# A change to a kernel

A Trainium2 kernel in Tile. Each change is traced through the code before it is run; then its result is given, and at the end why.

## The inputs

From the reference program:

~~~python
D_MODEL = 1024
BATCH = 1
SEQ = 128
DEPTH = 2
DEC_BATCH = 1
DEC_SEQ = 256
PAST_LEN = 128
GRID_W = 64
MLA_HEADS = 6
MLA_NOPE = 64
MLA_ROPE = 32
MLA_QK = MLA_NOPE + MLA_ROPE
MLA_V = 64
Q_LORA = 256
KV_LORA = 128
NA_HEADS = 6
NA_HD = 64
NA_KR = 8
NA_KW = 16
DF_HEADS = 4
DF_HD = 64
DF_QK = 32
MLA_W = MLA_HEADS * MLA_V
NA_W = NA_HEADS * NA_HD
DF_W = DF_HEADS * DF_HD
MIX_W = MLA_W + NA_W + DF_W
SPLIT_SIZES = (Q_LORA, KV_LORA, MLA_ROPE, NA_W, NA_W, NA_W, DF_W, DF_W, DF_W)
IN_COLS = Q_LORA + KV_LORA + MLA_ROPE + 3 * NA_W + 3 * DF_W
D_FF = -(-8 * D_MODEL // (3 * 256)) * 256
ROPE_BASE = 10000.0
EPS = 1e-6
Q_BLOCK = 128
NEG = -1e30
kernel_name = 'hybrid_mla_natten_diff_dit_step'
~~~

The reference program's inputs, by name, type and shape:

~~~text
x_prompt: float32 [1, 128, 1024]
x_sample: float32 [1, 256, 1024]
cache_mla_ckv: float32 [1, 2, 128, 128]
cache_mla_krope: float32 [1, 2, 128, 32]
cache_na_k: float32 [1, 2, 6, 128, 64]
cache_na_v: float32 [1, 2, 6, 128, 64]
cache_df_k: float32 [1, 2, 4, 128, 64]
cache_df_v: float32 [1, 2, 4, 128, 64]
c: float32 [1, 1024]
c_ctx: float32 [1024]
w_mod: float32 [2, 1024, 6144]
b_mod: float32 [2, 6144]
g_mix: float32 [2, 1024]
w_in: float32 [2, 1024, 2336]
g_qa: float32 [2, 256]
w_uq: float32 [2, 256, 576]
g_kva: float32 [2, 128]
w_ukv: float32 [2, 128, 768]
g_mla_q: float32 [2, 96]
g_mla_k: float32 [2, 96]
g_na_q: float32 [2, 64]
g_na_k: float32 [2, 64]
na_rpb: float32 [2, 6, 15, 31]
g_df_q: float32 [2, 32]
g_df_k: float32 [2, 32]
df_lq1: float32 [2, 32]
df_lk1: float32 [2, 32]
df_lq2: float32 [2, 32]
df_lk2: float32 [2, 32]
g_df_sub: float32 [2, 64]
w_out: float32 [2, 1024, 1024]
g_ffn: float32 [2, 1024]
w_gate: float32 [2, 1024, 2816]
w_up: float32 [2, 1024, 2816]
w_down: float32 [2, 2816, 1024]
~~~

## The kernel

This version passes the check below. Parts that the changes do not touch are left out, as marked.

~~~python
import math
from contextlib import ExitStack
import numpy as np
import concourse.bass as bass
import concourse.tile as tile
from concourse import mybir
from concourse._compat import with_exitstack
F32 = mybir.dt.float32
F32R = mybir.dt.float32r
AF = mybir.ActivationFunctionType
ALU = mybir.AluOpType
AX = mybir.AxisListType
P = 128
DM = 1024
KD = DM // P
NT = 384
NL = 256
# ... lines 18 to 23 left out
GRID_W = 64
CHUNKS = ((0, 416), (416, 384), (800, 384), (1184, 384), (1568, 512), (2080, 256))
PC_BMOD, PC_GMIX, PC_GFFN, PC_GQA, PC_GKVA, PC_NAQ, PC_NAK, PC_SUB, PC_MQ, PC_MK, PC_W = (
    0, 48, 56, 64, 66, 67, 68, 69, 70, 71, 72)
PR_MQ, PR_MK, PR_NAK, PR_DQ, PR_DK, PR_KVA, PR_L, PR_W = 0, 96, 192, 256, 288, 320, 448, 576
CA_CKV, CA_KR, CA_NAK, CA_NAV, CA_DFK, CA_DFV, CA_W = 0, 128, 160, 544, 928, 1184, 1440
KEY0 = {"P": 0, 0: 128, 1: 256, 2: 384}
@with_exitstack
def trunk(ctx: ExitStack, tc, xT_d, cv_d, pcol_d, prow_d, cache_d, dfk_d, rope_d, bias_d, ident_d,
          w_mod, w_in, w_uq, w_ukv, w_out, w_gate, w_up, w_down, yT_d, new_d):
    nc = tc.nc
    PSUM = bass.MemoryType.PSUM
    cst = ctx.enter_context(tc.tile_pool(name="cst", bufs=1))
    act = ctx.enter_context(tc.tile_pool(name="act", bufs=1))
    par = ctx.enter_context(tc.tile_pool(name="par", bufs=1))
    raw = ctx.enter_context(tc.tile_pool(name="raw", bufs=3))
    wsp = ctx.enter_context(tc.tile_pool(name="wsp", bufs=3))
    sm = ctx.enter_context(tc.tile_pool(name="sm", bufs=4))
    ps_m = ctx.enter_context(tc.tile_pool(name="ps_m", bufs=1, space=PSUM))
    cnt = [0]
    def nm(s):
        cnt[0] += 1
        return f"{s}_{cnt[0]}"
    def bank(pool, tag):
        return pool.tile([P, 512], F32, tag=tag, name=nm(tag))
    pools = {}
    def phase(name, **tags):
        if "es" in pools:
            pools["es"].close()
            pools.clear()
        pools["es"] = e = ExitStack()
        for t, n in tags.items():
            pools[t] = e.enter_context(tc.tile_pool(name=f"ps_{name}_{t}", bufs=n, space=PSUM))
    def acc(tag="a"):
        return bank(pools[tag], tag)
    def small(n):
        return sm.tile([P, 16], F32, tag="small", name=nm("small"), bufs=32)[:, :n]
    def tps():
        return bank(pools["t"], "t")
# ... lines 63 to 74 left out
    ident = cst.tile([P, P], F32, name="ident")
# ... lines 76 to 80 left out
    def load(src, shape):
        r = raw.tile([P, 2048], F32, tag="raw", name=nm("raw"))
        n = 1
        for s in shape:
            n *= s
        v = r[:, :n]
        if len(shape) == 2:
            v = v.rearrange("p (a b) -> p a b", a=shape[0])
        nc.sync.dma_start(v, src)
        return v
    def split(src, shape):
        a, b = shape
        hi = wsp.tile([P, 1024], F32R, tag="wh", name=nm("wh"))[:, :a * b].rearrange("p (a b) -> p a b", a=a)
        lo = wsp.tile([P, 1024], F32R, tag="wl", name=nm("wl"))[:, :a * b].rearrange("p (a b) -> p a b", a=a)
        nc.scalar.activation(hi, src, AF.Copy)
        nc.vector.tensor_tensor(lo, src, hi.bitcast(F32), op=ALU.subtract)
        return hi, lo
    w_order, w_ready, w_next = [], {}, [0]
    raws = {}
    def w_raw(key, src, shape):
        if key not in raws:
            raws[key] = load(src, shape)
# ... lines 103 to 113 stand in the diff
                        for sub, ww in ((0, w),) if w is not None else ((0, w_gate), (1, w_up)):
                            w_order.append(((name, l, mb + m, sub), (name, l, mb, sub),
                                            ww[l, :, mb * P:(mb + 2) * P].rearrange("(k p) c -> p k c", p=P), [KD, 256],
                                            slice(0, KD), slice(m * P, (m + 1) * P), (KD, P)))
            for m in range(KD):
                for kb in range(0, KF, 11):
# ... lines 120 to 123 left out
    def w_get(*key, ahead=2):
        want = next(i for i, o in enumerate(w_order) if o[0] == key)
        while w_next[0] <= min(want + ahead, len(w_order) - 1):
            k, rk, src, rs, ks, cs, shape = w_order[w_next[0]]
            r = w_raw(rk, src, rs)
            w_ready[k] = split(r[:, ks, cs], shape)
            w_next[0] += 1
        return w_ready.pop(key)
    def mm3(out, sh, sl, mh, ml, first, last):
        nc.tensor.matmul(out, sh, mh, start=first, stop=False)
        nc.tensor.matmul(out, sh, ml, start=False, stop=False)
        nc.tensor.matmul(out, sl, mh, start=False, stop=last)
    mods = [cst.tile([P, 48, 2], F32, name=f"mod{l}") for l in range(DEPTH)]
    aff = [cst.tile([P, 2, KD, 2], F32, name=f"aff{l}") for l in range(DEPTH)]
# ... lines 138 to 149 stand in the diff
                for i in range(2):
                    nc.sync.dma_start(t[:, i], w_mod[l, kb * P:(kb + 2) * P, cols[2 * i]:cols[2 * i] + 512].rearrange("(k p) c -> p k c", p=P))
                ws = [[t[:, g // 2, k, (g % 2) * n:(g % 2) * n + n] for g in range(4)] for k in range(2)]
            for k in range(kn):
                for g in range(4):
                    nc.tensor.matmul(pm[32 * g:32 * g + 32, :n], sv[:, kb + k, :], ws[k][g],
                                     start=(kb + k == 0), stop=(kb + k == KD - 1), tile_position=(0, 32 * g))
            yield
        ev = sm.tile([P, 512], F32, tag="mev", name=nm("mev"), bufs=1)
        nc.scalar.activation(ev[:, :n], pm[:, :n], AF.Copy)
        nb = n // P
        pt = tps().rearrange("p (b r) -> p b r", r=P)
        for b in range(nb):
            nc.tensor.transpose(pt[:, b, :], ev[:, b * P:(b + 1) * P], ident)
        for g in range(4):
            c0 = cols[g] // P
            nc.vector.tensor_tensor(
# ... lines 167 to 174 stand in the diff
    def mod_steps(n):
        while n > 0 and mod_q:
            try:
                next(mod_q[0])
                n -= 1
            except StopIteration:
                mod_q.pop(0)
    def mod_until(gen):
        while gen in mod_q:
            mod_steps(1)
    def mod_aff(l, i, k0, k1):
        c0, g0 = (8, PC_GMIX) if i == 0 else (32, PC_GFFN)
        nc.vector.scalar_tensor_tensor(
            aff[l][:, i, k0:k1], mods[l][:, c0 + k0:c0 + k1, :], 1.0,
            pcol[l][:, g0 + k0:g0 + k1].unsqueeze(2).to_broadcast([P, k1 - k0, 2]), op0=ALU.add, op1=ALU.mult)
    STREAMS = ((0, NL, 0), (NL, NT, 1))
    def norm_add(st, k):
        sq = sm.tile([P, NT], F32, tag="row", name=nm("sq"), bufs=6)
        nc.scalar.activation(sq, xT[:, k, :], AF.Square)
        if k == 0:
            st["acc"] = sq
        elif k < KD - 1:
# ... lines 197 to 209 stand in the diff
        nc.gpsimd.tensor_tensor(rs, ms, mhalf[:, :3], op=ALU.pow)
# ... lines 211 to 219 stand in the diff
            nc.vector.tensor_tensor(t, xT[:, k, :], bc, op=ALU.mult)
            for a, b, v in STREAMS:
                nc.vector.tensor_scalar(t[:, a:b], t[:, a:b], aff[l][:, 0, k, v:v + 1],
                                        mods[l][:, k, v:v + 1], op0=ALU.mult, op1=ALU.add)
            nc.scalar.activation(hh[:, k, :], t, AF.Copy)
            nc.vector.tensor_tensor(hl[:, k, :], t, hh[:, k, :].bitcast(F32), op=ALU.subtract)
# ... lines 226 to 240 left out
    def bc3(ap, n):
        return ap.unsqueeze(2).to_broadcast([P, ap.shape[1], n])
    def bcm(ap, n):
        return ap.unsqueeze(1).to_broadcast([P, n, ap.shape[1]])
# ... lines 245 to 251 left out
        nc.vector.tensor_tensor(out, out, tmp, op=ALU.add)
    w_plan()
    for l in range(DEPTH):
        pc = pcol[l]
        phase(f"in{l}", z=4, u=2, t=1)
        if l == 0:
            nst = {}
# ... lines 259 to 275 stand in the diff
        wk = es.enter_context(tc.tile_pool(name=f"wk{l}", bufs=2))
        def tok(n=576, dt=F32):
            return wk.tile([P, 576], dt, tag="tok", name=nm("tok"), bufs=6)[:, :n]
        def heads(ap, h):
            return ap.rearrange("p (h d) -> p h d", h=h)
# ... lines 281 to 295 stand in the diff
            g = prow[:, off:off + 32]
            nc.vector.tensor_tensor(tb[:, :, 0, :], rope[:, :, 0, :], bcm(g, 2), op=ALU.mult)
            t5, r5 = (v[:, :, 1, :].rearrange("p t (h s e) -> p t h s e", h=2, s=2) for v in (tb, rope))
            g4 = g.rearrange("p (h s e) -> p h s e", h=2, s=2)
            for s in range(2):
                nc.vector.tensor_tensor(t5[:, :, :, s, :], r5[:, :, :, s, :],
# ... lines 302 to 304 left out
        lp = sm.tile([P, 2, 32], F32, tag="lp", name=nm("lp"), bufs=1)
        lq = prow[:, PR_L:PR_L + 128].rearrange("p (a b c) -> p a b c", a=2, b=2)
        nc.vector.tensor_tensor(lp, lq[:, :, 0, :], lq[:, :, 1, :], op=ALU.mult)
        ls = small(2)
        nc.vector.tensor_reduce(ls, lp, axis=AX.X, op=ALU.add)
        le = small(2)
# ... lines 311 to 316 stand in the diff
        def pump(n):
# ... lines 318 to 327 stand in the diff
                    for k in range(2):
                        mm3(z[t][:, :n], hh[:, kb + k, s], hl[:, kb + k, s], wh[:, k, :], wl[:, k, :],
# ... lines 330 to 336 stand in the diff
        mskr = ws.tile([P, 4], F32, name=f"mskr{l}")
        nc.vector.tensor_copy(ckT[:, 0:P], cache[:, CA_CKV:CA_CKV + P])
        mla = [units(3, 96) for _ in range(2)]
        vm = ws.tile([P, 4, 6, 64], F32, name=f"vm{l}")
        def key_rope(i, src, tab):
            junk = wk.tile([P, 8, 32], F32, tag="rt", name=nm("rt"), bufs=3)
# ... lines 343 to 350 left out
        def done_a(t, z):
            ms = small(2)
            junk = tok()
            nc.scalar.activation(junk[:, 0:256], z[:, 0:256], AF.Square, scale=1.0 / 16, accum_out=ms[:, 0:1])
            nc.scalar.activation(junk[:, 256:384], z[:, 256:384], AF.Square, scale=128.0 ** -0.5, accum_out=ms[:, 1:2])
            rs = small(2)
# ... lines 357 to 367 left out
            def transposes():
                pt = tps()
                for j in range(3):
                    nc.tensor.transpose(pt[:, j * P:(j + 1) * P], n[:, j * P:(j + 1) * P], ident)
                for j in range(2):
                    nc.scalar.activation(cqT[:, j, t * P:(t + 1) * P], pt[:, j * P:(j + 1) * P], AF.Copy,
                                         scale=pc[:, PC_GQA + j:PC_GQA + j + 1])
                nc.scalar.activation(ckT[:, KEY0[t]:KEY0[t] + P], pt[:, 256:384], AF.Copy, scale=pc[:, PC_GKVA:PC_GKVA + 1])
            todo.append(transposes)
        def heads_T(which, n, c0, col):
            def half(j):
                pt = tps()[:96, :NT].rearrange("p (h t) -> p h t", h=3)
# ... lines 380 to 387 stand in the diff
            ms = small(6)
            for c in range(2):
                zq = acc("u")
                for k in range(2):
                    nc.tensor.matmul(zq[:, :288], cqT[:, k, s], wuq[:, k, c * 288:(c + 1) * 288], start=(k == 0), stop=(k == 1))
                junk = tok()
                nc.scalar.activation(junk[:, :288], zq[:, :288], AF.Square)
                nc.vector.tensor_reduce(ms[:, 3 * c:3 * c + 3], heads(junk[:, :288], 3), axis=AX.X, op=ALU.add)
                zz.append(zq)
# ... lines 397 to 412 stand in the diff
            zz = []
            ms = small(6)
            for c in range(2):
                zk = acc("u")
                nc.tensor.matmul(zk[:, :384], ckT[:, k0:k0 + P], wukv[:, c * 384:(c + 1) * 384], start=True, stop=True)
                zv = heads(zk[:, :384], 3)
                jv = heads(tok(192), 3)
                nc.scalar.activation(jv, zv[:, :, 0:64], AF.Square, scale=96.0 ** -0.5)
                nc.vector.tensor_reduce(ms[:, 3 * c:3 * c + 3], jv, axis=AX.X, op=ALU.add)
                nc.scalar.activation(vm[:, i, 3 * c:3 * c + 3, :], zv[:, :, 64:128], AF.Copy)
                zz.append(zv)
            rs = small(6)
            rsqrt(rs, ms, mskr[:, i:i + 1])
            n = heads(tok(), 6)
            for c in range(2):
# ... lines 428 to 440 stand in the diff
                nc.scalar.activation(junk, z[:, :384], AF.Square, scale=1.0 if which == 0 else 0.125)
                ms = small(6)
                nc.vector.tensor_reduce(ms, heads(junk, 6), axis=AX.X, op=ALU.add)
                rs = small(6)
                rsqrt(rs, ms, 64 * EPS if which == 0 else EPS)
                n = tok(384)
                nc.vector.tensor_tensor(heads(n, 6), heads(z[:, :384], 6), bc3(rs, 64), op=ALU.mult)
                if which == 1 and t == 2:
                    nk = tok(384)
                    nc.gpsimd.tensor_tensor(heads(nk, 6), heads(n, 6), bcm(prow[:, PR_NAK:PR_NAK + 64], 6), op=ALU.mult)
                    nc.gpsimd.dma_start(new_d[l, :, CA_NAK:CA_NAK + 384], nk)
                def transposes():
                    pt = tps()[:, :NT].rearrange("p (h t) -> p h t", h=3)
                    for j in range(3):
                        nc.tensor.transpose(pt[:, j, :], n[:, j * P:(j + 1) * P], ident)
                    if which == 0:
# ... lines 457 to 466 stand in the diff
                nc.gpsimd.dma_start(new_d[l, :, CA_NAV:CA_NAV + 384], vn[:, 3].rearrange("p h d -> p (h d)"))
        g1(3, done_nv, 2)
        dfo = []
        def done_d(t, z):
            if not dfo:
                pump(len(todo))
                dfo.append(ws.tile([P, 3, 16, 32], F32, tag="m2", name=nm("dfo")))
            junk = tok(512)
# ... lines 475 to 478 left out
            rs = small(16)
# ... lines 480 to 483 left out
            for i, (tb, off) in enumerate((("dq", PR_DQ), ("dk", PR_DK))):
                hs = slice(8 * i, 8 * i + 8)
                if t < 2:
                    tmp = wk.tile([P, 8, 32], F32, tag="rt", name=nm("rt"), bufs=3)
                    rot_into(dfo[0][:, t, hs, :], n[:, hs, :], 8, tabs[tb][:, t], tmp)
                else:
# ... lines 490 to 503 stand in the diff
        ol = act.tile([P, KD, NT], F32R, tag="hl", name=nm("ol"))
# ... lines 505 to 527 stand in the diff
            st = {}
            def lat(i, t):
                def s1():
                    if i == 0 and t == 0:
                        st["pT"] = [wk.tile([P, 3, NL], F32, tag="pT", name=nm("pT"), bufs=4) for _ in range(2)]
                        if biased:
                            st["bias"] = wk.tile([P, 2, 6, 64], F32, tag="bias", name=nm("bias"))
                            nc.sync.dma_start(st["bias"], bias_d[l, :, h0:h0 + 2])
                    ps = acc("s")[:, :NT]
                    nc.tensor.matmul(ps, qs[i][:, t * P:(t + 1) * P], ks[i][:, 0:NT], start=True, stop=True)
                    if biased:
# ... lines 539 to 547 stand in the diff
                return s1, s2, None
            def own():
                def s1():
                    maps = []
                    for i in range(2):
                        if biased or i == 0:
# ... lines 554 to 562 stand in the diff
                def s3():
                    po = acc("o")
                    for b in range(3):
                        for i in range(2):
                            nc.tensor.matmul(po[64 * i:64 * i + 64, 0:NL], v[:, b, h0 + i, :], st["pT"][i][:, b, :],
                                             start=(b == 0), stop=(b == 2), tile_position=(0, 64 * i))
# ... lines 569 to 579 left out
        def df_unit(h):
            qd, kd = dfu[h] = units(2, P, F32R)
# ... lines 582 to 584 left out
            nc.scalar.activation(kd[:, :, 0:P], kc, AF.Copy)
            nc.vector.tensor_tensor(kd[64:, :, 0:P], kc[64:], kd[64:, :, 0:P].bitcast(F32), op=ALU.subtract)
            def tile_T(t):
                src = dfo[0][:, t].rearrange("p (i a) d -> p i a d", i=2)[:, :, 2 * h:2 * h + 2, :]
                sts = []
                for i in range(2):
# ... lines 591 to 597 stand in the diff
                def second():
                    pt = tps().rearrange("p (i a t) -> p i a t", i=2, a=2)
                    for i in range(2):
                        for a in range(2):
                            w = sts[i][:, a, 1 - i:5 - i, :].rearrange("p s d -> p (s d)")
                            nc.tensor.matmul(pt[:, i, a, :], w, identr, start=True, stop=True)
# ... lines 604 to 613 left out
        def df_steps(h):
            st = {}
            def part(t):
                nk = NT if t < 2 else P
                nb = nk // P
                def s1():
                    qd, kd = dfu[h]
                    while ready[h]:
                        pump(1)
# ... lines 623 to 645 stand in the diff
                def s3():
# ... lines 647 to 656 stand in the diff
                    rsqrt(rs, ms, EPS)
                    if h % 2 == 0:
# ... lines 659 to 665 stand in the diff
                            kt = 6 + h // 2
                            nc.scalar.activation(oh[:, kt, :], pt, AF.Copy, scale=subg)
                            nc.vector.scalar_tensor_tensor(ol[:, kt, :], pt, subg, oh[:, kt, :].bitcast(F32),
                                                           op0=ALU.mult, op1=ALU.subtract)
                        todo.append(last)
# ... lines 671 to 673 left out
        def mla_pair(j):
            hs = [2 * j, 2 * j + 1]
# ... lines 676 to 679 left out
        at = {}
        for j in range(2):
            mla_pair(j)
        at[len(steps)] = 0
        mla_pair(2)
        at[len(steps)] = 1
        na_pair(0)
        df_steps(0)
        at[len(steps)] = 2
        na_pair(1)
        df_steps(1)
        at[len(steps)] = 3
# ... lines 692 to 698 stand in the diff
                df_unit(at[i])
            if i < len(steps):
                steps[i][0]()
            if 2 <= i < len(steps) + 2:
                steps[i - 2][1]()
# ... lines 704 to 727 stand in the diff
        sh2 = mods[l][:, 24:32, :]
        nc.scalar.activation(fh[:, :, NT:], sh2, AF.Copy)
        nc.vector.tensor_tensor(fl[:, :, NT:], sh2, fh[:, :, NT:].bitcast(F32), op=ALU.subtract)
# ... lines 731 to 736 stand in the diff
                wh, wl = w_get("gu", l, m, sub)
                po = acc()
# ... lines 739 to 761 stand in the diff
            for kb in (0, 6, 11, 17):
                wh, wl = w_get("down", l, m, kb)
                for k in range(6 if kb in (0, 11) else 5):
                    mm3(po[:, :NT], wh[:, k, :], wl[:, k, :], uh[:, kb + k, :], ul[:, kb + k, :],
                        kb + k == 0, kb + k == KF - 1)
# ... lines 767 to 780 stand in the diff
def _bias_index():
    p = np.arange(P)
    half, cq = p // GRID_W, p % GRID_W
    u = np.arange(6)
    ck = np.arange(GRID_W)
# ... lines 786 to 800 left out
def kernel(**inputs):
# ... lines 802 to 814 left out
    prow = np.concatenate([a["g_mla_q"], a["g_mla_k"], a["g_na_k"], a["g_df_q"], a["g_df_k"], a["g_kva"],
# ... lines 816 to 820 left out
    cache = np.concatenate([a["cache_mla_ckv"][0].transpose(0, 2, 1), a["cache_mla_krope"][0],
# ... lines 822 to 825 left out
    bias = rpb[:, :, _bias_index()].transpose(0, 2, 1, 3, 4)
# ... lines 827 to 838 left out
    for n, v in feeds.items():
        v = np.ascontiguousarray(v)
        arrays[f"in_{n}"] = v
        args.append(nc.dram_tensor(f"in_{n}", v.shape, mybir.dt.from_np(v.dtype), kind="ExternalInput").ap())
    for n, s in outs.items():
        args.append(nc.dram_tensor(f"out_{n}", s, F32, kind="ExternalOutput").ap())
# ... lines 845 to 856 left out
~~~

## The check

Each version is built for the chip and then run in the instruction-level simulator with its race detector on. The run must end, and the outputs must be finite and agree with the reference within bounds. A version can fail by a data race, a semaphore race, a deadlock, NaN or inf, wrong values, a read of memory that it has not written, or a refusal by the build. The simulator fills memory that was never written with NaN and refuses most reads of bytes that still belong to an earlier tile. Tile gives a tile its slot at its first write; tiles of one tag take their slots in the order in which the code first writes them, while other ready work may be reordered; a deadlock over slots is found when the kernel is built.

## Change 1, to the kernel above

~~~diff
--- before.py
+++ after.py
@@ -103,11 +103,13 @@
         return raws[key]
     def w_plan():
         for l in range(DEPTH):
-            for c0, n in CHUNKS:
-                for kb in range(0, KD, 2):
-                    w_order.append((("in", l, c0, kb), ("in", l, c0, kb // 4),
-                                    w_in[l, kb // 4 * 512:(kb // 4 + 1) * 512, c0:c0 + n].rearrange("(k p) c -> p k c", p=P), [4, n],
-                                    slice(kb % 4, kb % 4 + 2), slice(0, n), (2, n)))
+            blocks = [(c0, n, kb) for c0, n in CHUNKS for kb in range(0, KD, 2)]
+            if l == 0:
+                blocks[2:6] = blocks[4:6] + blocks[2:4]
+            for c0, n, kb in blocks:
+                w_order.append((("in", l, c0, kb), ("in", l, c0, kb // 4),
+                                w_in[l, kb // 4 * 512:(kb // 4 + 1) * 512, c0:c0 + n].rearrange("(k p) c -> p k c", p=P), [4, n],
+                                slice(kb % 4, kb % 4 + 2), slice(0, n), (2, n)))
             for name, w, nt in (("out", w_out, KD), ("gu", None, KF)):
                 for mb in range(0, nt, 2):
                     for m in range(2):
@@ -138,12 +140,12 @@
     pcol = [cst.tile([P, PC_W], F32, name=f"pcol{l}") for l in range(DEPTH)]
     for l in range(DEPTH):
         nc.gpsimd.dma_start(pcol[l], pcol_d[l])
-    def mod_set(l, cols, n):
+    def mod_set(l, cols, n, pre=()):
         pm = bank(ps_m, "m")
         kn = 512 // n
         for kb in range(0, KD, kn):
             if kn == 1:
-                w = load(w_mod[l, kb * P:(kb + 1) * P, cols[0]:cols[0] + 2048], [2048])
+                w = pre[kb] if kb < len(pre) else load(mod_rows(l, kb, cols[0]), [2048])
                 ws = [[w[:, g * n:(g + 1) * n] for g in range(4)]]
             else:
                 t = raw.tile([P, 2, 2, 512], F32, tag="raw", name=nm("raw"))
@@ -167,8 +169,10 @@
                 mods[l][:, c0:c0 + nb, :], pt[:, :nb, 32 * g:32 * g + 2],
                 pcol[l][:, PC_BMOD + c0:PC_BMOD + c0 + nb].unsqueeze(2).to_broadcast([P, nb, 2]), op=ALU.add)
     mod_q = []
-    def mod_full(l, q):
-        yield from mod_set(l, [q * 2048 + g * 512 for g in range(4)], 512)
+    def mod_rows(l, kb, c0):
+        return w_mod[l, kb * P:(kb + 1) * P, c0:c0 + 2048]
+    def mod_full(l, q, pre=()):
+        yield from mod_set(l, [q * 2048 + g * 512 for g in range(4)], 512, pre)
         if q != 1:
             mod_aff(l, q // 2, 0, KD)
         yield
@@ -197,13 +201,12 @@
             nc.vector.tensor_tensor(st["acc"], st["acc"], sq, op=ALU.add)
         else:
             st["last"] = sq
-    def norm_rstd(st, tag, fill=lambda n: None):
+    def norm_rstd(st, tag):
         pm = acc(tag)
         for i, sq in enumerate((st["acc"], st["last"])):
             for t in range(3):
                 nc.tensor.matmul(pm[:, t:t + 1], sq[:, t * P:(t + 1) * P], ones[:, 0:1],
                                  start=(i == 0 and t == 0), stop=(i == 1 and t == 2))
-            fill(1)
         ms = small(3)
         nc.vector.tensor_scalar(ms, pm[:, :3], 1.0 / DM, EPS, op0=ALU.mult, op1=ALU.add)
         rs = small(3)
@@ -211,9 +214,10 @@
         dg = sm.tile([P, 3, P], F32, tag="row", name=nm("dg"), bufs=6)
         for t in range(3):
             nc.vector.tensor_scalar(dg[:, t, :], ident, rs[:, t:t + 1], None, op0=ALU.mult)
+        yield
         bc = acc(tag)
         nc.tensor.matmul(bc[:, :NT], ones, dg, start=True, stop=True)
-        return bc[:, :NT]
+        yield bc[:, :NT]
     def norm_apply(l, bc, hh, hl, k0, k1):
         for k in range(k0, k1):
             t = sm.tile([P, NT], F32, tag="row", name=nm("nt"), bufs=6)
@@ -259,17 +263,29 @@
             for k in range(KD):
                 norm_add(nst, k)
             bc1s = sm.tile([P, NT], F32, tag="row", name="bc1s", bufs=6)
-            nc.scalar.activation(bc1s, norm_rstd(nst, "u"), AF.Copy)
+            nc.scalar.activation(bc1s, list(norm_rstd(nst, "u"))[1], AF.Copy)
             hh = act.tile([P, KD, NT], F32R, tag="hh", name=nm("hh"))
             hl = act.tile([P, KD, NT], F32R, tag="hl", name=nm("hl"))
+            z0 = {}
             for h in range(2):
                 for _ in mod_set(0, [h * 512, h * 512 + 256, 1024 + h * 512, 1024 + h * 512 + 256], 256):
                     pass
                 mod_aff(0, 0, 4 * h, 4 * h + 4)
                 norm_apply(0, bc1s, hh, hl, 4 * h, 4 * h + 4)
-            mod_gens = {}
+                if h == 0:
+                    for ci in range(2):
+                        c0, n = CHUNKS[ci]
+                        z0[ci] = [acc("z" if ci == 0 or t == 0 else "u") for t in range(3)]
+                        for kb in (0, 2):
+                            wh, wl = w_get("in", 0, c0, kb, ahead=1 if (ci, kb) < (1, 2) else 0)
+                            for t in range(3):
+                                for k in range(2):
+                                    s = slice(t * P, (t + 1) * P)
+                                    mm3(z0[ci][t][:, :n], hh[:, kb + k, s], hl[:, kb + k, s], wh[:, k, :], wl[:, k, :],
+                                        kb + k == 0, False)
+            mod_gens, early = {}, []
             for key in ((0, 1), (0, 2), (1, 0), (1, 1), (1, 2)):
-                mod_gens[key] = mod_full(*key)
+                mod_gens[key] = mod_full(*key, pre=early if key == (1, 1) else ())
                 mod_q.append(mod_gens[key])
         es = ExitStack()
         ws = es.enter_context(tc.tile_pool(name=f"ws{l}", bufs=1))
@@ -281,15 +297,16 @@
         def units(h, dims, dt=F32):
             return (ws.tile([P, 3, NT], dt, tag="qu", name=nm("qu"), bufs=3)[:dims, :h, :],
                     ws.tile([P, 3, 512], dt, tag="ku", name=nm("ku"), bufs=3)[:dims, :h, :])
+        dma = nc.sync if l == 0 else nc.gpsimd
         cache = ws.tile([P, 160], F32, name=f"cache{l}")
-        nc.gpsimd.dma_start(cache, cache_d[l, :, 0:160])
+        dma.dma_start(cache, cache_d[l, :, 0:160])
         prow = par.tile([P, PR_W], F32, tag="prow", name=nm("prow"))
         nc.gpsimd.dma_start(prow, prow_d[l:l + 1, :].to_broadcast([P, PR_W]))
         wuq = ws.tile([P, 2, 576], F32, tag="m1", name=nm("wuq"))
-        nc.gpsimd.dma_start(wuq, w_uq[l].rearrange("(k p) c -> p k c", p=P))
+        dma.dma_start(wuq, w_uq[l].rearrange("(k p) c -> p k c", p=P))
         m2 = ws.tile([P, 1536], F32, tag="m2", name=nm("m2"))
         wukv = m2[:, 768:]
-        nc.gpsimd.dma_start(wukv, w_ukv[l])
+        dma.dma_start(wukv, w_ukv[l])
         tabs = {}
         for name, off in (("mq", PR_MQ + 64), ("mk", PR_MK + 64), ("dq", PR_DQ), ("dk", PR_DK)):
             tb = par.tile([P, 2, 2, 32], F32, tag="tab" + name, name=nm("tab"))
@@ -311,6 +328,8 @@
         nc.scalar.activation(le, ls, AF.Exp)
         lam = par.tile([P, 1], F32, tag="lam", name=nm("lam"))
         nc.vector.tensor_scalar(lam, le[:, 0:1], le[:, 1:2], lam_init, op0=ALU.subtract, op1=ALU.add)
+        nlam = par.tile([P, 1], F32, tag="nlam", name=nm("nlam"))
+        nc.vector.tensor_scalar(nlam, lam, -1.0, None, op0=ALU.mult)
         subg = par.tile([P, 1], F32, tag="subg", name=nm("subg"))
         nc.vector.tensor_scalar(subg, pc[:, PC_SUB:PC_SUB + 1], 1.0 - lam_init, None, op0=ALU.mult)
         todo = []
@@ -318,10 +337,12 @@
             for _ in range(n):
                 if todo:
                     todo.pop(0)()
-        def g1(ci, done, n_pump):
+        slot = [0]
+        def g1(ci, done, every, most=100):
             c0, n = CHUNKS[ci]
-            z = [acc("z") for _ in range(3)]
-            for kb in range(0, KD, 2):
+            begun = l == 0 and ci < 2
+            z = z0[ci] if begun else [acc("z") for _ in range(3)]
+            for kb in range(4 if begun else 0, KD, 2):
                 wh, wl = w_get("in", l, c0, kb)
                 for t in range(3):
                     s = slice(t * P, (t + 1) * P)
@@ -330,7 +351,10 @@
                             kb + k == 0, kb + k == KD - 1)
                     if kb == KD - 2:
                         done(t, z[t])
-                pump(n_pump)
+                    slot[0] += 1
+                    if slot[0] % every == 0 and most:
+                        pump(1)
+                        most -= 1
         cqT = m2[:, :768].rearrange("p (k t) -> p k t", k=2)
         ckT = ws.tile([P, 512], F32, name=f"ckT{l}")
         krt = ws.tile([P, 4, 32], F32, name=f"krt{l}")
@@ -380,8 +404,7 @@
                 for h in range(3):
                     nc.tensor.transpose(pt[:, h, :], n[:, 3 * j + h, :], ident)
                 nc.scalar.activation(mla[j][which][:, :, c0:c0 + P], pt, AF.Copy, scale=col[:96, :])
-            todo.append(lambda: half(0))
-            todo.append(lambda: half(1))
+            todo[1:1] = [lambda: half(0), lambda: half(1)]
         def up_q(t):
             s = slice(t * P, (t + 1) * P)
             zz = []
@@ -397,16 +420,17 @@
             rs = small(6)
             rsqrt(rs, ms, 96 * EPS)
             n = heads(tok(), 6)
+            tail = n[:, :, 64:96]
+            tmp, tmp2 = (wk.tile([P, 8, 32], F32, tag="rt", name=nm("rt"), bufs=3)[:, :6, :] for _ in range(2))
             for c in range(2):
-                nc.vector.tensor_tensor(n[:, 3 * c:3 * c + 3, :], heads(zz[c][:, :288], 3), bc3(rs[:, 3 * c:3 * c + 3], 96), op=ALU.mult)
-            tail = n[:, :, 64:96]
+                hs = slice(3 * c, 3 * c + 3)
+                zv = heads(zz[c][:, :288], 3)
+                nc.vector.tensor_tensor(n[:, hs, 0:64], zv[:, :, 0:64], bc3(rs[:, hs], 64), op=ALU.mult)
+                nc.vector.tensor_tensor(tmp2[:, hs, :], zv[:, :, 64:96], bc3(rs[:, hs], 32), op=ALU.mult)
             if t < 2:
-                tmp = wk.tile([P, 8, 32], F32, tag="rt", name=nm("rt"), bufs=3)[:, :6, :]
-                tmp2 = wk.tile([P, 8, 32], F32, tag="rt", name=nm("rt"), bufs=3)[:, :6, :]
-                nc.gpsimd.tensor_copy(tmp2, tail)
                 rot_into(tail, tmp2, 6, tabs["mq"][:, t], tmp)
             else:
-                nc.vector.tensor_tensor(tail, tail, bcm(prow[:, PR_MQ + 64:PR_MQ + 96], 6), op=ALU.mult)
+                nc.vector.tensor_tensor(tail, tmp2, bcm(prow[:, PR_MQ + 64:PR_MQ + 96], 6), op=ALU.mult)
             heads_T(0, n, t * P, pc[:, PC_MQ:PC_MQ + 1])
         def up_kv(i):
             k0 = KEY0["P"] if i == 0 else KEY0[i - 1]
@@ -428,13 +452,13 @@
                 nc.vector.tensor_tensor(n[:, 3 * c:3 * c + 3, 0:64], zz[c][:, :, 0:64], bc3(rs[:, 3 * c:3 * c + 3], 64), op=ALU.mult)
             nc.vector.tensor_tensor(n[:, :, 64:96], bcm(krt[:, i, :], 6), bc3(rs, 32), op=ALU.mult)
             heads_T(1, n, k0, pc[:, PC_MK:PC_MK + 1])
-        g1(0, done_a, 0)
-        todo += [lambda: up_kv(0), lambda: up_q(0), lambda: up_kv(1), lambda: up_q(1), lambda: up_kv(2),
-                 lambda: up_q(2), lambda: up_kv(3)]
+        g1(0, done_a, 100)
+        for f, i in ((up_kv, 0), (up_q, 0), (up_kv, 1), (up_q, 1), (up_kv, 2), (up_q, 2), (up_kv, 3)):
+            todo += [lambda f=f, i=i: f(i), lambda: None]
         qTn, kTn = units(3, P)
         vn = ws.tile([P, 4, 6, 64], F32, name=f"vn{l}")
-        nc.gpsimd.dma_start(kTn[:, :, 0:P], cache_d[l, :, CA_NAK:CA_NAK + 384].rearrange("p (a b) -> p a b", a=3))
-        nc.gpsimd.dma_start(vn[:, 0].rearrange("p h d -> p (h d)"), cache_d[l, :, CA_NAV:CA_NAV + 384])
+        dma.dma_start(kTn[:, :, 0:P], cache_d[l, :, CA_NAK:CA_NAK + 384].rearrange("p (a b) -> p a b", a=3))
+        dma.dma_start(vn[:, 0].rearrange("p h d -> p (h d)"), cache_d[l, :, CA_NAV:CA_NAV + 384])
         def done_n(which):
             def done(t, z):
                 junk = tok(384)
@@ -457,10 +481,10 @@
                         nc.scalar.activation(qTn[:, :, t * P:(t + 1) * P], pt, AF.Copy, scale=pc[:, PC_NAQ:PC_NAQ + 1])
                     else:
                         nc.scalar.activation(kTn[:, :, KEY0[t]:KEY0[t] + P], pt, AF.Copy, scale=pc[:, PC_NAK:PC_NAK + 1])
-                todo.append(transposes)
+                todo.insert(min(t + 1, len(todo)), transposes)
             return done
-        g1(1, done_n(0), 1)
-        g1(2, done_n(1), 1)
+        g1(1, done_n(0), 1 if l == 0 else 2, 3 if l == 0 else 100)
+        g1(2, done_n(1), 2)
         def done_nv(t, z):
             nc.scalar.activation(vn[:, 1 + t].rearrange("p h d -> p (h d)"), z[:, :384], AF.Copy)
             if t == 2:
@@ -490,14 +514,14 @@
                     nc.vector.tensor_tensor(dfo[0][:, t, hs, :], n[:, hs, :], bcm(prow[:, off:off + 32], 8), op=ALU.mult)
             if t == 2:
                 nc.gpsimd.dma_start(new_d[l, :, CA_DFK:CA_DFK + 256], dfo[0][:, t, 8:16, :].rearrange("p h d -> p (h d)"))
-        g1(4, done_d, 2)
+        g1(4, done_d, 1)
         vd = ws.tile([P, 4, 4, 64], F32, tag="m1", name=nm("vd"))
         nc.gpsimd.dma_start(vd[:, 0].rearrange("p h d -> p (h d)"), cache_d[l, :, CA_DFV - 256:CA_DFV])
         def done_dv(t, z):
             nc.scalar.activation(vd[:, 1 + t].rearrange("p h d -> p (h d)"), z[:, :256], AF.Copy)
             if t == 2:
                 nc.gpsimd.dma_start(new_d[l, :, CA_DFV:CA_DFV + 256], vd[:, 3].rearrange("p h d -> p (h d)"))
-        g1(5, done_dv, 2)
+        g1(5, done_dv, 1)
         pump(len(todo))
         phase(f"at{l}", s=3, o=2, t=2)
         oh = act.tile([P, KD, NT], F32R, tag="hh", name=nm("oh"))
@@ -505,23 +529,25 @@
         def softmax(maps):
             n = sum(ps.shape[1] for ps in maps)
             nk = maps[0].shape[2]
-            mx = small(n)
-            e = wk.tile([P, NT], F32, tag="e", name=nm("e"), bufs=5)[:, :n * nk].rearrange("p (n k) -> p n k", n=n)
-            su = small(n)
-            i = 0
+            mx, su, r = small(n), small(n), small(n)
+            es_ = []
             for ps in maps:
+                i = len(es_)
                 nc.vector.tensor_reduce(mx[:, i:i + ps.shape[1]], ps, axis=AX.X, op=ALU.max, negate=True)
+                if nk == NT or i == 0:
+                    e = wk.tile([P, NT], F32, tag="e", name=nm("e"), bufs=5)
                 for j in range(ps.shape[1]):
-                    nc.scalar.activation(e[:, i, :], ps[:, j, :], AF.Exp, bias=mx[:, i:i + 1], accum_out=su[:, i:i + 1])
-                    i += 1
-            r = small(n)
+                    i = len(es_)
+                    es_.append(e if nk == NT else e[:, i * nk:(i + 1) * nk])
+                    nc.scalar.activation(es_[i], ps[:, j, :], AF.Exp, bias=mx[:, i:i + 1], accum_out=su[:, i:i + 1])
             nc.vector.reciprocal(r, su)
-            return e, r
+            return es_, su, r
         def blocks_T(e):
-            n = e.shape[1] // P
-            pt = tps()[:, :n * P].rearrange("p (b t) -> p b t", t=P)
-            for b in range(n):
-                nc.tensor.transpose(pt[:, b, :], e[:, b * P:(b + 1) * P], ident)
+            if not isinstance(e, list):
+                e = [e[:, b:b + P] for b in range(0, e.shape[1], P)]
+            pt = tps()[:, :len(e) * P].rearrange("p (b t) -> p b t", t=P)
+            for b, x in enumerate(e):
+                nc.tensor.transpose(pt[:, b, :], x, ident)
             return pt
         steps = []
         def pair_steps(kt, qs, ks, v, h0, biased):
@@ -539,9 +565,11 @@
                         u0 = 2 - 2 * t
                         nc.vector.tensor_tensor(ps[:, P:NT], ps[:, P:NT],
                                                 st["bias"][:, i, u0:u0 + 4, :].rearrange("p u c -> p (u c)"), op=ALU.add)
-                    e, r = softmax([ps.unsqueeze(1)])
-                    e = e[:, 0, :]
-                    nc.vector.tensor_scalar(e, e, r, None, op0=ALU.mult)
+                    (e,), _, r = softmax([ps.unsqueeze(1)])
+                    if t == 1:
+                        nc.gpsimd.tensor_tensor(e, e, r.to_broadcast([P, NT]), op=ALU.mult)
+                    else:
+                        nc.vector.tensor_scalar(e, e, r, None, op0=ALU.mult)
                     st[i, t] = e
                 def s2():
                     nc.scalar.activation(st["pT"][i][:, :, t * P:(t + 1) * P], blocks_T(st[i, t]), AF.Copy)
@@ -554,9 +582,9 @@
                             ps = acc("s")[:, :NL].rearrange("p (n k) -> p n k", n=2)
                             maps.append(ps[:, 0:1, :] if biased else ps)
                         nc.tensor.matmul(ps[:, 0 if biased else i, :], qs[i][:, NL:NT], ks[i][:, NT:512], start=True, stop=True)
-                    e, r = softmax(maps)
-                    nc.vector.tensor_tensor(e, e, bc3(r, P), op=ALU.mult)
-                    st["own"] = e.rearrange("p n k -> p (n k)")
+                    st["own"], _, r = softmax(maps)
+                    for i, e in enumerate(st["own"]):
+                        nc.vector.tensor_scalar(e, e, r[:, i:i + 1], None, op0=ALU.mult)
                 def s2():
                     st["pTc"] = wk.tile([P, 2, P], F32, tag="pTc", name=nm("pTc"))
                     nc.scalar.activation(st["pTc"], blocks_T(st["own"]), AF.Copy)
@@ -591,7 +619,7 @@
                     st = tok(320, F32R).rearrange("p (a s d) -> p a s d", a=2, s=5)
                     sb = src[:, i].unsqueeze(2).to_broadcast([P, 2, 2, 32])
                     nc.scalar.activation(st[:, :, 0:2, :], sb, AF.Copy)
-                    nc.vector.tensor_tensor(st[:, :, 2:4, :], sb, st[:, :, 0:2, :].bitcast(F32), op=ALU.subtract)
+                    nc.gpsimd.tensor_tensor(st[:, :, 2:4, :], sb, st[:, :, 0:2, :].bitcast(F32), op=ALU.subtract)
                     if i == 0:
                         nc.scalar.activation(st[:, :, 4, :], src[:, 0], AF.Copy)
                     sts.append(st)
@@ -623,23 +651,18 @@
                     if t == 0:
                         st["o"] = acc("o")[:, :192]
                     kr = slice(0, NT) if t < 2 else slice(NT, 512)
-                    ee = []
-                    if t < 2:
-                        for a in range(2):
-                            ps = acc("s")[:, :NT]
-                            nc.tensor.matmul(ps, qd[:, a, t * P:(t + 1) * P], kd[:, a, kr], start=True, stop=True)
-                            e, r = softmax([ps.unsqueeze(1)])
-                            ee.append((e[:, 0, :], r))
-                    else:
-                        ps = acc("s")[:, :NL].rearrange("p (n k) -> p n k", n=2)
-                        for a in range(2):
-                            nc.tensor.matmul(ps[:, a, :], qd[:, a, t * P:(t + 1) * P], kd[:, a, kr], start=True, stop=True)
-                        e, r = softmax([ps])
-                        ee = [(e[:, a, :], r[:, a:a + 1]) for a in range(2)]
-                    (e1, r1), (e2, r2) = ee
-                    nc.vector.tensor_scalar(e2, e2, r2, lam, op0=ALU.mult, op1=ALU.mult)
-                    nc.vector.scalar_tensor_tensor(e1, e1, r1, e2, op0=ALU.mult, op1=ALU.subtract)
+                    maps = []
+                    for a in range(2):
+                        if t < 2 or a == 0:
+                            ps = acc("s")[:, :NT if t < 2 else NL].rearrange("p (n k) -> p n k", k=nk)
+                            maps.append(ps)
+                        nc.tensor.matmul(ps[:, a if t == 2 else 0, :], qd[:, a, t * P:(t + 1) * P], kd[:, a, kr], start=True, stop=True)
+                    (e1, e2), su, r = softmax(maps)
+                    c = small(1)
+                    nc.vector.scalar_tensor_tensor(c, su[:, 0:1], nlam, r[:, 1:2], op0=ALU.mult, op1=ALU.mult)
+                    nc.vector.scalar_tensor_tensor(e1, e2, c, e1, op0=ALU.mult, op1=ALU.add)
                     st[t] = e1
+                    st["r", t] = r[:, 0:1]
                 def s2():
                     st["p", t] = wk.tile([P, 3, NL], F32, tag="pT", name=nm("pTd"), bufs=4)[:, :nb, :P]
                     nc.scalar.activation(st["p", t], blocks_T(st[t]), AF.Copy)
@@ -647,10 +670,13 @@
                     for b in range(nb):
                         nc.tensor.matmul(st["o"][:, t * 64:(t + 1) * 64], st["p", t][:, b, :], vd[:, b if t < 2 else 3, h, :],
                                          start=(b == 0), stop=(b == nb - 1))
+                    if t == 0:
+                        st["n"] = tok(192)
+                    nc.scalar.activation(st["n"][:, t * 64:(t + 1) * 64], st["o"][:, t * 64:(t + 1) * 64], AF.Copy, scale=st["r", t])
                     if t < 2:
                         return
                     junk = tok(192)
-                    nc.scalar.activation(junk, st["o"], AF.Square, scale=0.125)
+                    nc.scalar.activation(junk, st["n"], AF.Square, scale=0.125)
                     ms = small(3)
                     nc.vector.tensor_reduce(ms, heads(junk, 3), axis=AX.X, op=ALU.add)
                     rs = small(3)
@@ -659,7 +685,7 @@
                         outs[h // 2] = wk.tile([P, NT], F32, tag="e", name=nm("dn"), bufs=5)
                     n = outs[h // 2]
                     nc.vector.tensor_tensor(n.rearrange("p (t i d) -> p t i d", t=3, i=2)[:, :, h % 2, :],
-                                            heads(st["o"], 3), bc3(rs, 64), op=ALU.mult)
+                                            heads(st["n"], 3), bc3(rs, 64), op=ALU.mult)
                     if h % 2 == 1:
                         def last():
                             pt = blocks_T(n).rearrange("p b t -> p (b t)")
@@ -692,7 +718,15 @@
         na_pair(2)
         df_steps(2)
         df_steps(3)
-        n_mod = 27 if l == 0 else 12
+        n_mod = 18 if l == 0 else 15
+        head_start = {}
+        def out_part(m, po, k0, k1):
+            if m not in head_start:
+                head_start[m] = (po, w_get("out", l, m, 0, ahead=1))
+            po, (wh, wl) = head_start[m]
+            for k in range(k0, k1):
+                mm3(po[:, :NT], wh[:, k, :], wl[:, k, :], oh[:, k, :], ol[:, k, :], k == 0, k == KD - 1)
+            return po
         due = 0
         for i in range(len(steps) + 3):
             if i in at:
@@ -704,24 +738,27 @@
             pump(1)
             if 3 <= i and steps[i - 3][2]:
                 steps[i - 3][2]()
-            while due < n_mod * (i + 1) // len(steps):
+            while due < n_mod * (i + 3) // len(steps):
                 mod_steps(1)
                 due += 1
+            if i == len(steps) - 1:
+                mod_until(mod_gens[(l, 1)])
+                mod_until(mod_gens[(l, 2)])
+            if i == len(steps):
+                out_part(0, bank(ps_m, "m"), 0, 7)
+            if i == len(steps) + 1:
+                out_part(1, acc("o"), 0, 7)
         pump(len(todo))
-        mod_until(mod_gens[(l, 1)])
-        mod_until(mod_gens[(l, 2)])
         es.close()
-        phase(f"ff{l}", a=6, t=1)
         es = ExitStack()
         ff = es.enter_context(tc.tile_pool(name=f"ff{l}", bufs=1))
         fh = ff.tile([P, KD, NT + 2], F32R, name=f"fh{l}")
         fl = ff.tile([P, KD, NT + 2], F32R, name=f"fl{l}")
         nst = {}
         for m in range(KD):
-            wh, wl = w_get("out", l, m, 0)
-            po = acc()
-            for k in range(KD):
-                mm3(po[:, :NT], wh[:, k, :], wl[:, k, :], oh[:, k, :], ol[:, k, :], k == 0, k == KD - 1)
+            if m == 2:
+                phase(f"ff{l}", a=6, t=1)
+            po = out_part(m, None, 7, KD) if m < 2 else out_part(m, acc(), 0, KD)
             gated(l, m, po, 16)
             gain_split(l, m, fh, fl)
             norm_add(nst, m)
@@ -731,6 +768,7 @@
         rb = ff.tile([P, NT], F32, name=f"rb{l}")
         uh = ff.tile([P, KF, NT], F32R, name=f"uh{l}")
         ul = ff.tile([P, KF, NT], F32R, name=f"ul{l}")
+        waiting = []
         for m in range(KF):
             pos = []
             for sub in range(2):
@@ -739,23 +777,32 @@
                 for k in range(KD):
                     mm3(po[:, :NT + 2], wh[:, k, :], wl[:, k, :], fh[:, k, :], fl[:, k, :], k == 0, k == KD - 1)
                 pos.append(po)
+            waiting.append((m, pos))
             if m == 0:
-                nc.scalar.activation(rb, norm_rstd(nst, "a"), AF.Copy)
-            pp = []
-            for po in pos:
-                sc = small(2)
-                nc.vector.tensor_copy(sc, po[:, NT:NT + 2])
-                t = sm.tile([P, NT], F32, tag="row", name=nm("gt"), bufs=6)
-                nc.vector.tensor_tensor(t, po[:, :NT], rb, op=ALU.mult)
-                pp.append((t, sc))
-            (g, gs), (u, us) = pp
-            for a, b, v in STREAMS:
-                nc.scalar.activation(g[:, a:b], g[:, a:b], AF.Silu, bias=gs[:, v:v + 1])
-                nc.vector.scalar_tensor_tensor(u[:, a:b], u[:, a:b], us[:, v:v + 1], g[:, a:b], op0=ALU.add, op1=ALU.mult)
-            nc.scalar.activation(uh[:, m, :], u, AF.Copy)
-            nc.vector.tensor_tensor(ul[:, m, :], u, uh[:, m, :].bitcast(F32), op=ALU.subtract)
+                rstd = norm_rstd(nst, "a")
+                next(rstd)
+                continue
+            if m == 1:
+                nc.scalar.activation(rb, next(rstd), AF.Copy)
+            for mm, pos in waiting:
+                pp = []
+                for po in pos:
+                    sc = small(2)
+                    nc.vector.tensor_copy(sc, po[:, NT:NT + 2])
+                    t = sm.tile([P, NT], F32, tag="row", name=nm("gt"), bufs=6)
+                    nc.vector.tensor_tensor(t, po[:, :NT], rb, op=ALU.mult)
+                    pp.append((t, sc))
+                (g, gs), (u, us) = pp
+                for a, b, v in STREAMS:
+                    nc.scalar.activation(g[:, a:b], g[:, a:b], AF.Silu, bias=gs[:, v:v + 1])
+                    nc.vector.scalar_tensor_tensor(u[:, a:b], u[:, a:b], us[:, v:v + 1], g[:, a:b], op0=ALU.add, op1=ALU.mult)
+                nc.scalar.activation(uh[:, mm, :], u, AF.Copy)
+                nc.vector.tensor_tensor(ul[:, mm, :], u, uh[:, mm, :].bitcast(F32), op=ALU.subtract)
+            waiting = []
         if l + 1 < DEPTH:
-            mod_until(mod_gens[(l + 1, 0)])
+            for i in range(2):
+                early.append(act.tile([P, 2048], F32, tag=("hh", "hl")[i], name=nm("early")))
+                nc.gpsimd.dma_start(early[i], mod_rows(l + 1, i, 2048))
         nst = {}
         for m in range(KD):
             po = acc()
@@ -767,14 +814,20 @@
             gated(l, m, po, 40)
             if l + 1 < DEPTH:
                 norm_add(nst, m)
+                if m < 7:
+                    mod_steps(1 if m < 5 else 2)
             else:
                 nc.gpsimd.dma_start(yT_d[:, m, :], xT[:, m, :])
         if l + 1 < DEPTH:
+            assert mod_gens[(l + 1, 0)] not in mod_q[1:]
+            mod_steps(1)
+            rstd = norm_rstd(nst, "a")
+            next(rstd)
+            mod_steps(1)
+            bc = next(rstd)
+            mod_steps(1)
             hh = act.tile([P, KD, NT], F32R, tag="hh", name=nm("hh"))
             hl = act.tile([P, KD, NT], F32R, tag="hl", name=nm("hl"))
-            mod_steps(2)
-            bc = norm_rstd(nst, "a", mod_steps)
-            mod_steps(2)
             norm_apply(l + 1, bc, hh, hl, 0, KD)
         es.close()
     phase("end")
~~~

### Trace

1. The diff, hunk by hunk.
- `w_plan`: permutes layer 0's first eight "in" blocks; touches tags raw, wh, wl.
- `mod_set` / `mod_rows` / `mod_full`: `pre` tiles may replace raw loads.
- `norm_rstd`: becomes a generator with two yields.
- Layer 0 start: `z0` holds 4 "z" and 2 "u" banks across the second `mod_set`.
- DMA queue choice for cache, wuq, wukv, kTn, vn; new `nlam`.
- `g1`: starts at kb 4 if begun; pumps by `slot`, `every`, `most`.
- `heads_T`, `up_q`, todo order: insertions, no-ops, tags rt and tok.
- `softmax`, `blocks_T`, `lat`, `own`, `df_steps`: lists of e tiles; normalisation deferred to `st["n"]` (tag tok).
- Attention loop: `n_mod` 18/15, `i + 3`, `mod_until` moved, `out_part` in an "m" bank and an "o" bank.
- ff: phase opens at m == 2; `waiting`; `early` in tags hh/hl; mod steps inside the down loop.

2. Weight order. `blocks[2:6] = blocks[4:6] + blocks[2:4]` gives c0k0, c0k2, c1k0, c1k2, c0k4, c0k6, c1k4, c1k6. The `w_get` calls have ahead 1, 1, 1, 0, so they split indices 0-1, 2, 3, none. Both half raws are then fully used before `mod_set` for h = 1 loads its own. `g1(0)` asks for index 4, prefetching to 6: three wh tiles in three slots. The order matches use.

3. Do the `u` banks held by `z0[1]` block `up_kv` or `up_q`? `g1(0, done_a, 100)` makes 6 slots and never pumps. `done_a` has three visible appends of `transposes`. `g1(1, done_n(0), 1, 3)` pumps at kb 4 for t = 0, 1, 2, which takes exactly those three; then `most` is 0. `done_n` reads z[1] and z[2] at kb 6 before any later pump. Closed on the printed lines by `if slot[0] % every == 0 and most`; lines in `done_a` left out could only matter if they also appended.

4. `heads_T`: when `up_kv(0)` is popped, `todo[0]` is its no-op, so the halves land behind it and ahead of `up_q(0)`. In `up_q`, `tmp2` is fully written by the two c trips (heads 0-2, 3-5) before `rot_into` or the t == 2 multiply reads it. The lambdas bind f and i by default arguments. Each PSUM multiply has one PSUM tensor input, which the Trainium skill's PSUM page permits for VectorE.

5. Softmax. For `lat`, one map [P,1,384] gives one e tile. For `own`, nk = 128, e is allocated at i = 0 and cut at 0 and 128. For df t < 2 two tiles, for t = 2 one. The new weights: c = su1·(-lam)·r2, e1 + c·e2, then times r1 on the output; this equals e1·r1 - lam·e2·r2. The scale `st["r", t]` is [P,1] and the rows of `st["o"]` are queries, so the axis is right. The GpSimd multiply in `lat` at t == 1 uses SBUF only.

6. Mod stepping. `mod_full` with n = 512 has kn = 1: `mod_set` yields after each of kb 0..7, and the ninth `next` does the evacuation and stops at the last `yield`. A tenth `next` raises StopIteration. So a generator is 9 steps, and after 18 steps (0,2) sits at its final yield, still in `mod_q`.

7. The attention loop in layer 0. If each of the six pairs gives 4 `lat` steps and one `own`, and each df head 3, there are 30 + 12 = 42 steps (the appends of the pairs are left out). `due` reaches 18 at i = 39, as 18·42//42. At i = 40 and 41 it is still 18 (774//42, 792//42).
At i = 41 come `mod_until(mod_gens[(l, 1)])`, already popped, and `mod_until(mod_gens[(l, 2)])`. Is the latter only a pop? `mod_steps(1)` gets StopIteration, pops, and n is still 1, so `while n > 0 and mod_q` runs `next` on (1,0). That executes `pm = bank(ps_m, "m")` and the kb 0 matmuls.
At i = 42, 18·45//42 = 19, so another step does kb 1, before `if i == len(steps)` in that same trip. This second count holds for any step total up to 54.

8. Then `out_part(0, bank(ps_m, "m"), 0, 7)` runs. `ps_m` has `bufs=1`, and the slot belongs to `pm` of (1,0). When is `pm` released? After `nc.scalar.activation(ev[:, :n], pm[:, :n], AF.Copy)`, the ninth step. At i = 44, 18·47//42 = 20 gives kb 2. The rest, kb 3..7 and the evacuation, come only from `mod_steps(1 if m < 5 else 2)` in the down loop, after the whole gate/up loop.

9. Can the scheduler move those steps ahead? kb 3 needs `load(...)`, a tile of tag "raw", whose tiles are first written in code order. All gate/up raws, and some down raws, precede it. A raw frees only after its `split`, which needs a wh and a wl slot of three; those free only after the `mm3` that use them. Each gate/up `mm3` chain begins by reading `fh[:, 0, :]`, written by `gain_split(l, 0, fh, fl)` after `gated(l, 0, po, 16)`, which reads the `po` of `out_part(0)`.

10. So the ring is: `out_part(0)` waits for the "m" bank; the bank waits for (1,0) to end; (1,0) kb 3 waits for raw slots behind the gate/up weights; those wait for wh/wl, held for matmuls that wait for `fh`; `fh` waits for `out_part(0)`. Independent work drains, but nothing breaks the ring. The second tile of "m" cannot share the bank, since `bufs=1`.

11. Does another consumer empty (1,0) in time? The old `mod_until(mod_gens[(l + 1, 0)])` is removed, and in any case it stood after the gate/up loop. The `assert` only checks that (1,0) is not behind another generator, so it passes. In layer 1 nothing follows (1,2), so the case is layer 0's alone.

12. Remaining places. The `o` bank for `out_part(1)`: df head 2's `st["o"]` has its last read at i = 41, so one of two slots frees, and `gated` for m = 1 precedes the phase change at m == 2. `waiting` holds 4 of 6 "a" banks and `norm_rstd` two more, in order. `early[0]` needs 2048 floats, within the 3072 of tag hh, and (1,1) starts at column 2048, agreeing with `mod_rows(l + 1, i, 2048)`. No earlier failure appears.

13. Weighing. The arithmetic, operands and `z0` banks hold on the visible lines. The ring in step 10 is certain on every schedule and is met when the build assigns slots, before any simulation. The forecast is a deadlock over the single "m" bank, with `out_part(0)` against the unfinished mod generator (1,0).

Verdict before the run: it deadlocks (chance of passing: 10 in 100).

### Result

The version deadlocked.

~~~text
DeadlockException: Deadlock detected!
Tile early_1013_4698 (needed by I-4699, InstDMACopy from kernel.py::805) is waiting for a slot of tag 'hh' of pool 'act' (bufs=1); all of that tag's slots are held by oh_304_1451.
Tile early_1014_4700 (needed by I-4701, InstDMACopy from kernel.py::805) is waiting for a slot of tag 'hl' of pool 'act' (bufs=1); all of that tag's slots are held by ol_305_1452.
Tile m_722_2690 (needed by I-2691, InstMatmult from kernel.py::135) is waiting for a slot of tag 'm' of pool 'ps_m' (bufs=1); all of that tag's slots are held by m_716_2666.
Tile raw_781_3158 (needed by I-3159, InstDMACopy from kernel.py::89) is waiting for a slot of tag 'raw' of pool 'raw' (bufs=3); all of that tag's slots are held by raw_760_3005, raw_764_3048, raw_777_3127.
Tile wh_767_3054 (needed by I-3056, InstActivation from kernel.py::95) is waiting for a slot of tag 'wh' of pool 'wsp' (bufs=3); all of that tag's slots are held by wh_300_1391, wh_761_3007, wh_765_3050.
If the tiles on a line above must be live at the same time, raise bufs= for their tag or give some of them another tag.
  line 898, in kernel: with tile.TileContext(nc, schedule_with_timeline_sim=True) as tc:
~~~

## Trying a fix

Steps 7 to 10 found this ring: m_722_2690 is the bank of out_part(0), and m_716_2666 is pm of the early-started (1,0). The raw, wh, oh and ol lines follow from it. The repair tried here is to finish (0,2) without starting (1,0), and to hold due at n_mod.

~~~diff
--- before.py
+++ after.py
@@ -186,5 +186,7 @@
     def mod_until(gen):
         while gen in mod_q:
-            mod_steps(1)
+            for _ in mod_q[0]:
+                pass
+            mod_q.pop(0)
     def mod_aff(l, i, k0, k1):
         c0, g0 = (8, PC_GMIX) if i == 0 else (32, PC_GFFN)
@@ -739,5 +741,5 @@
             if 3 <= i and steps[i - 3][2]:
                 steps[i - 3][2]()
-            while due < n_mod * (i + 3) // len(steps):
+            while due < min(n_mod, n_mod * (i + 3) // len(steps)):
                 mod_steps(1)
                 due += 1
~~~

Layer 0 now makes exactly 18 steps, then drops (0,2), so the m bank is free for out_part(0). The nine steps in the down loop finish (1,0), and the three after it start (1,1), which reads early[0] and early[1] before hh and hl are taken again. Layer 1's 15 steps fit the six left of (1,1) plus nine of (1,2). The remaining risk is a value or slot fault past the old deadlock, which left the simulation unreached. Chance of passing: 87 in 100.

The patched version passed the check.

The run confirms that the build no longer deadlocks and that the whole check passes; the patched version was not run on a chip. It does not prove either hunk alone. The patch cures the fault for the check, and gives up only the unplanned early start of (1,0) in layer 0's attention loop. Another bank for `out_part(0)` would be another place to mend, but it would leave the step count of (1,0) shifted.

## Why change 1 failed

The rule comes from the code (`bufs=1`) and the message: a second tile of tag "m" waits until the first is released, so when `out_part(0)` asks for the bank, no generator may hold it whose remaining steps wait for work that needs that product. Before the change, an overrun of the queue was harmless here, because the output products used `acc()`.

On a chip. The build stops while the instructions are being ordered, so no program exists and nothing reaches a chip.

The trace in hindsight. One claim is false, though harmless: in layer 0, `done_n(0)` inserts its `transposes` at indices 1 to 3 before `up_kv(0)` is popped, so `todo[0]` is then a `transposes` and not the no-op of step 4; the halves still land ahead of `up_q(0)`. Step 7 decided it, with the pop that falls through to (1,0) and the uncapped count, and its numbers and its bound of 54 hold when recounted. Steps 8 to 10 name the ring. Step 7's total of 42 rests on left-out appends, as it says, and step 3 on left-out lines of `done_a`. Step 9 also rests on the bodies of `gated` and `gain_split`, which are not printed. The patched version keeps the `z0` banks, softmax, `waiting` and `early`, so those closed doubts are settled for the check. The trace named no second fault, and the run showed none.

To carry over. When a bufs=1 PSUM bank fed by a queue of generators gets a second user, count the steps by hand: check that a drain which pops a finished generator does not start the next, and that a budget scaled by (i + 3) is capped.
